# A change to a kernel

A Trainium2 kernel in Tile. Each change is traced through the code before it is run; then its result is given, and at the end why.

## The inputs

From the reference program:

~~~python
D_MODEL = 1024
BATCH = 1
SEQ = 256
DEPTH = 2
GRID_W = 64
CTX_LEN = 256
N_MIXERS = 4
GROUP_WIDTH = D_MODEL // N_MIXERS
MIX_WIDTH = N_MIXERS * GROUP_WIDTH
HEAD_DIM = 64
HGRN_HEADS = GROUP_WIDTH // HEAD_DIM
HGRN_CHUNK = 16
CONV_WIDTH = 3
RET_HEADS = GROUP_WIDTH // HEAD_DIM
RET_CHUNK = 128
ATT_Q_HEADS = GROUP_WIDTH // HEAD_DIM
ATT_KV_HEADS = 2
ATT_GROUP = ATT_Q_HEADS // ATT_KV_HEADS
KV_WIDTH = ATT_KV_HEADS * HEAD_DIM
ATT_BLOCK_Q = 128
ROPE_THETA = 10000.0
N_EXPERT_GROUPS = 4
EXPERTS_PER_GROUP = 4
N_EXPERTS = N_EXPERT_GROUPS * EXPERTS_PER_GROUP
TOP_K_IN_GROUP = 2
D_EXPERT = D_MODEL // 2
NORM_EPS = 1e-6
SPLIT_SIZES = (GROUP_WIDTH,) * 12 + (GROUP_WIDTH, KV_WIDTH, KV_WIDTH)
IN_WIDTH = 13 * GROUP_WIDTH + 2 * KV_WIDTH
kernel_name = 'hybrid_head_group_diffusion_block'
_drawn_inputs = setup_inputs
def setup_inputs(seed: int = 0) -> dict:
    key = jax.random.key(seed)
    ks = jax.random.split(key, 24)
    def nrm(k, shape, scale):
        return jax.random.normal(k, shape, jnp.float32) * scale
    ret_base_logit = jnp.log(2.0 ** (5.0 + jnp.arange(RET_HEADS, dtype=jnp.float32)) - 1.0)
    return {
        'x': nrm(ks[0], (BATCH, SEQ, D_MODEL), 1.0),
        'c': nrm(ks[1], (BATCH, D_MODEL), 1.0),
        'ctx': nrm(ks[2], (BATCH, CTX_LEN, D_MODEL), 1.0),
        'c_ctx': nrm(ks[3], (D_MODEL,), 1.0),
        'ada_w': nrm(ks[4], (DEPTH, D_MODEL, 6 * D_MODEL), 0.5 * D_MODEL ** -0.5),
        'ada_b': nrm(ks[5], (DEPTH, 6 * D_MODEL), 0.02),
        'norm_mix': 1.0 + nrm(ks[6], (DEPTH, D_MODEL), 0.02),
        'norm_ffn': 1.0 + nrm(ks[7], (DEPTH, D_MODEL), 0.02),
        'w_in': nrm(ks[8], (DEPTH, D_MODEL, IN_WIDTH), D_MODEL ** -0.5),
        'hgrn_lb_logits': nrm(ks[9], (DEPTH, 2, GROUP_WIDTH), 0.5),
        'hgrn_norm': 1.0 + nrm(ks[10], (DEPTH, GROUP_WIDTH), 0.02),
        'conv_w': nrm(ks[11], (DEPTH, CONV_WIDTH, GROUP_WIDTH), CONV_WIDTH ** -0.5),
        'ret_decay_logit': ret_base_logit + nrm(ks[12], (DEPTH, 2, RET_HEADS), 0.1),
        'ret_norm': 1.0 + nrm(ks[13], (DEPTH, GROUP_WIDTH), 0.02),
        'q_norm': 1.0 + nrm(ks[14], (DEPTH, HEAD_DIM), 0.02),
        'k_norm': 1.0 + nrm(ks[15], (DEPTH, HEAD_DIM), 0.02),
        'w_out': nrm(ks[16], (DEPTH, MIX_WIDTH, D_MODEL), MIX_WIDTH ** -0.5),
        'router_group_w': nrm(ks[17], (DEPTH, D_MODEL, N_EXPERT_GROUPS), D_MODEL ** -0.5),
        'router_group_b': nrm(ks[18], (DEPTH, N_EXPERT_GROUPS), 0.01),
        'router_expert_w': nrm(ks[19], (DEPTH, D_MODEL, N_EXPERTS), D_MODEL ** -0.5),
        'router_expert_b': nrm(ks[20], (DEPTH, N_EXPERTS), 0.01),
        'expert_w_gate': nrm(ks[21], (DEPTH, N_EXPERTS, D_MODEL, D_EXPERT), D_MODEL ** -0.5),
        'expert_w_up': nrm(ks[22], (DEPTH, N_EXPERTS, D_MODEL, D_EXPERT), D_MODEL ** -0.5),
        'expert_w_down': nrm(ks[23], (DEPTH, N_EXPERTS, D_EXPERT, D_MODEL), D_EXPERT ** -0.5),
    }
def setup_inputs(seed=0):
    import zlib
    import numpy as np
    out = dict(_drawn_inputs(seed))
    spreads = {}
    factors = {'norm_mix': 3.121,
     'norm_ffn': 4.72,
     'hgrn_norm': 8.0,
     'ret_norm': 8.0,
     'q_norm': 8.0,
     'k_norm': 8.0,
     'router_group_b': 6.995,
     'router_expert_b': 8.0}
    for name, (base, spread) in spreads.items():
        noise = np.random.default_rng([zlib.crc32(name.encode()), seed]).standard_normal(out[name].shape)
        drawn = base * np.exp(spread * noise) if base else spread * noise
        out[name] = jnp.asarray(drawn.astype(out[name].dtype))
    for name, factor in factors.items():
        out[name] = (out[name] * factor).astype(out[name].dtype)
    return out
~~~

## The kernel

This version passes the check below. Parts that the changes do not touch are left out, as marked.

~~~python
from contextlib import ExitStack
import numpy as np
import concourse.bass as bass
import concourse.tile as tile
from concourse import mybir
from concourse.bass import ds
F32 = mybir.dt.float32
F32R = mybir.dt.float32r
BF16 = mybir.dt.bfloat16
I32 = mybir.dt.int32
U8 = mybir.dt.uint8
AF = mybir.ActivationFunctionType
OP = mybir.AluOpType
AX = mybir.AxisListType
D = 1024
NX = 256
NT = 512
DEPTH = 2
KT = D // 128
NE = 16
DE = 512
EPS = 1e-6
BLOCKS = (3, 2)
NSLAB = 19
V_ADAB, V_NMIX, V_NFFN, V_LB, V_HN, V_RN, V_CONV = 0, 48, 56, 64, 72, 74, 76
V_ROUT, V_QN, V_KN, V_DEC, V_RB = 82, 338, 402, 466, 474
V_END = 494
C_ID, C_BONE, C_SEL1, C_COS, C_SIN = 0, 128, 256, 384, 448
C_SEL20, C_PAR, C_REV4, C_SLOT, C_TRI, C_MEAN = 512, 532, 534, 538, 634, 762
C_END = 794
def host_consts():
    p = np.arange(128)
    c = np.zeros((128, C_END), np.float32)
    c[:, C_ID:C_ID + 128] = np.eye(128)
    c[:, C_BONE:C_BONE + 128] = (p[:, None] // 64 == p[None, :] // 64) / 64.0
    c[:, C_SEL1:C_SEL1 + 128] = (p[:, None] % 32 == 0)
    inv = (10000.0 ** (-np.arange(16, dtype=np.float32) / np.float32(16))).astype(np.float32)
    for ch in range(2):
        t = np.arange(128) + ch * 128
        row, col = (t // 64).astype(np.float32), (t % 64).astype(np.float32)
        ang = np.concatenate([row[:, None] * inv, col[:, None] * inv], -1).astype(np.float32)
        c[:, C_COS + 32 * ch:C_COS + 32 * ch + 32] = np.cos(ang)
        c[:, C_SIN + 32 * ch:C_SIN + 32 * ch + 32] = np.sin(ang)
    c[:, C_SEL20:C_SEL20 + 20] = (p[:, None] % 32 == np.arange(20)[None, :])
    c[:64, C_PAR + 1] = 1.0
    c[64:, C_PAR] = 1.0
    c[:, C_REV4:C_REV4 + 4] = [4, 3, 2, 1]
    c[:, C_SLOT:C_SLOT + 96] = np.arange(96)
    c[:, C_TRI:C_TRI + 128] = p[:, None] < p[None, :]
    c[:, C_MEAN:C_MEAN + 32] = 1.0 / D
    m = np.zeros((128, 7, 128), np.uint8)
    for i in range(7):
        B = 1 << i
        m[:, i] = (p[:, None] // (2 * B) == p[None, :] // (2 * B)) & (p[:, None] // B != p[None, :] // B)
    return c, m
def build(tc, xT, cT, vec, cst, msk, ada, w_in, w_out, wg, wu, wd, outT, es, dbg=None, blocks=BLOCKS):
    nc = tc.nc
    dbg = dbg or {}
    V, S, G, T = nc.vector, nc.scalar, nc.gpsimd, nc.tensor
    con = es.enter_context(tc.tile_pool(name="con", bufs=1))
    slab = es.enter_context(tc.tile_pool(name="slab", bufs=NSLAB))
    wk = es.enter_context(tc.tile_pool(name="wk", bufs=2))
    psp = es.enter_context(tc.tile_pool(name="ps", bufs=8, space=bass.MemoryType.PSUM))
    cnt = [0]
    def nm(s):
        cnt[0] += 1
        return f"{s}_{cnt[0]}"
    def sl(shape, dt=F32, name="s"):
        return slab.tile([128] + list(shape), dt, name=nm(name), tag="s")
    def ps(shape=(512,), name="ps"):
        return psp.tile([128] + list(shape), F32, name=nm(name), tag="ps")
    def wt(shape, tag, dt=F32, bufs=None):
        if tag == "t":
            return wk.tile([128, 516], F32, name=nm(tag), tag=tag, bufs=8)[:, :shape[0]]
        return wk.tile([128] + list(shape), dt, name=nm(tag), tag=tag, **({"bufs": bufs} if bufs else {}))
    def tap(name, ap, idx=None):
        if name in dbg:
            nc.scalar.dma_start(dbg[name] if idx is None else dbg[name][idx], ap)
    def mm(out, lhsT, rhs, start, stop, **kw):
        T.matmul(out, lhsT, rhs, start=start, stop=stop, **kw)
    def act(out, in_, f=AF.Copy, **kw):
        S.activation(out, in_, f, **kw)
    def tt(out, a, b, op, eng=V):
        eng.tensor_tensor(out, a, b, op=op)
    cs_raw = con.tile([128, KT, 2], F32, name="cs_raw")
    nc.scalar.dma_start(cs_raw, cT)
    cb = con.tile([128, C_END], F32, name="cb")
    vb = con.tile([128, DEPTH, V_END], F32, name="vb")
    mk = con.tile([128, 7, 128], U8, name="mk")
    nc.scalar.dma_start(vb, vec)
    nc.scalar.dma_start(cb, cst)
    nc.scalar.dma_start(mk, msk)
    ident = cb[:, C_ID:C_ID + 128]
    bone = cb[:, C_BONE:C_BONE + 128]
    sel1 = cb[:, C_SEL1:C_SEL1 + 128]
    mean32 = cb[:, C_MEAN:C_MEAN + 32]
    par = cb[:, C_PAR:C_PAR + 2]
    epst = con.tile([128, 1], F32, name="epst")
    V.memset(epst, EPS)
    tri = con.tile([128, 128], BF16, name="tri")
    ones = con.tile([128, 128], BF16, name="ones")
    G.memset(ones, 1.0)
    csil = con.tile([128, KT, 32], F32, name="csil")
    G.memset(csil, 0.0)
    sg0 = con.tile([128, KT, 2], F32, name="sg0")
    act(sg0, cs_raw, AF.Sigmoid)
    tt(csil[:, :, 0:2], cs_raw, sg0, OP.mult)
    V.tensor_copy(tri, cb[:, C_TRI:C_TRI + 128])
    plan = []
    def add(src):
        plan.append(src)
    def add_layer_mix(l):
        for u in range(7):
            for h in range(2):
                add(w_in[l, u][:, 4 * h:4 * h + 4, :])
    def add_ada(l, us):
        for u in us:
            for h in range(2):
                add(ada[l, u][:, 4 * h:4 * h + 4, :])
    def add_out(l):
        for u in range(2):
            for h in range(2):
                add(w_out[l, u][:, 4 * h:4 * h + 4, :])
    def add_exp(l):
        for e in range(NE):
            for src in (wg, wu):
                r = src[l, e].rearrange("(p j) f -> p j f", j=8)
                for h in range(2):
                    add(r[:, 4 * h:4 * h + 4, :])
            r = wd[l, e].rearrange("(p j) d -> p j d", j=4)
            for h in range(2):
                add(r[:, 2 * h:2 * h + 2, :])
    add_ada(0, range(0, 4))
    add_layer_mix(0)
    add_ada(0, range(4, 6))
    add_out(0)
    add_ada(0, range(6, 12))
    add_ada(1, range(12))
    add_exp(0)
# ... lines 140 to 142 left out
    issued, taken, tiles = [0], [0], {}
    depth = [4]
    def issue(n):
        while issued[0] < min(n, len(plan)):
            i = issued[0]
            src = plan[i]
            t = sl(src.shape[1:], name="w")
            nc.sync.dma_start(t, src)
            tiles[i] = t
            issued[0] += 1
    def take():
        i = taken[0]
        issue(i + 1)
        issue(i + 1 + depth[0])
        taken[0] += 1
        return tiles.pop(i)
    mods = [con.tile([128, 48, 2], F32, name=f"mods{l}") for l in range(DEPTH)]
    def ada_unit(l, u):
        pm = ps(name="ada")
        for h in range(2):
            w = take()
            for kk in range(4):
                k = 4 * h + kk
                M = 32 if k == 0 else 2
                for c in range(4):
                    T.matmul(pm[32 * c:32 * c + M, 0:128], csil[:, k, 0:M], w[:, kk, c * 128:(c + 1) * 128],
                             start=(k == 0), stop=(k == 7), skip_group_check=True)
        sb = wt([128], "adas")
        act(sb, pm[:, 0:128])
        pt = ps(name="adaT")
        T.transpose(pt[:, 0:128], sb, ident)
        tt(mods[l][:, 4 * u:4 * u + 4, :], pt[:, 0:128].rearrange("p (c r) -> p c r", r=32)[:, :, 0:2],
           vb[:, l, V_ADAB + 4 * u:V_ADAB + 4 * u + 4][:, :, None].to_broadcast([128, 4, 2]), OP.add)
    def gains(l, scale_kind, vofs):
        a = con.tile([128, 8, 2], F32, name=nm("gain"))
        V.scalar_tensor_tensor(a, mods[l][:, 8 * scale_kind:8 * scale_kind + 8, :], 1.0,
                               vb[:, l, vofs:vofs + 8][:, :, None].to_broadcast([128, 8, 2]),
                               op0=OP.add, op1=OP.mult)
        return a
    def rms(X, n):
        pp = ps(name="ss")
        for j in range(8):
            sq = wt([512], "t")
            act(sq[:, :n], X(j)[:, :n], AF.Square)
            g = j % 4
            mm(pp[32 * g:32 * g + 32, :n], mean32, sq[:, :n], j < 4, j >= 4)
        part = wt([512], "t")
        act(part[:, :n], pp[:, :n])
        pb = ps(name="ssb")
        mm(pb[:, :n], sel1, part[:, :n], True, True)
        r = wt([512], "t")
        act(r[:, :n], pb[:, :n], AF.Sqrt, bias=epst)
        V.reciprocal(r[:, :n], r[:, :n])
        return r
    def modulated(X, r, gain, shift, j, n, out):
        xn = wt([512], "t")
        tt(xn[:, :n], X(j)[:, :n], r[:, :n], OP.mult)
        for s in range(n // NX):
            V.tensor_scalar(out[:, s * NX:(s + 1) * NX], xn[:, s * NX:(s + 1) * NX],
                            gain[:, j, s:s + 1], shift[:, j, s:s + 1], op0=OP.mult, op1=OP.add)
    def pair(tiles_):
        return lambda j: tiles_[j // 4][:, j % 4]
    def mixers(l, X):
        full = l == 0
        NQ = NT if full else NX
        NCQ = NQ // 128
# ... lines 209 to 211 left out
        shift = m[:, 0:8, :]
        r = rms(X, NT)
        hh = [sl([4, 512], F32R, "hxh") for _ in range(2)]
        hl = [sl([4, 512], F32R, "hxl") for _ in range(2)]
        for j in range(8):
            h = wt([512], "t")
            modulated(X, r, gain, shift, j, NT, h)
            act(hh[j // 4][:, j % 4], h)
            tt(hl[j // 4][:, j % 4], h, hh[j // 4][:, j % 4].bitcast(F32), OP.subtract)
        hxh, hxl = pair(hh), pair(hl)
        def project(groups):
            for h in range(2):
                w = take()
                for k2 in range(2):
                    whi = wt([2, 512], "whi", F32R, bufs=2)
                    wlo = wt([2, 512], "wlo", F32R, bufs=2)
                    src = w[:, 2 * k2:2 * k2 + 2, :]
                    act(whi, src)
                    tt(wlo, src, whi.bitcast(F32), OP.subtract, G)
                    for kk in range(2):
                        k = 4 * h + 2 * k2 + kk
# ... lines 233 to 249 left out
        def silu_of(dst, p, n):
            s = wt([512], "t")
            act(s[:, :n], p, AF.Sigmoid)
            tt(dst, p, s[:, :n], OP.mult)
# ... lines 254 to 257 left out
        Q = sl([4, NQ], name="Q")
# ... lines 259 to 262 left out
        VS = sl([2048], name="VS")
# ... lines 264 to 267 left out
        pz = [ps(name="pz") for _ in range(4)]
        project([(pz[c], 'f', c, NT) for c in range(4)])
        Fg = sl([4, 512], name="F")
        Kp = sl([4, 512], name="K")
        if not full:
            lb = con.tile([128, 2, 4], F32, name="lb")
            dl = con.tile([128, 4], F32, name="dl")
# ... lines 275 to 285 left out
        TT = sl([2048], name="T")
# ... lines 287 to 290 left out
        B = 2
        while B <= 128:
            n = 4 * (NT // B)
            tb[B] = TT[:, o:o + n].rearrange("p (h n) -> p h n", h=4)
            o += n
            B *= 2
        def a_diag(h, ap_of=None):
            base = Am[h // 2][:, h % 2]
            dims = [[512, NCQ // 2], [384, 2], [1, 128]]
            return bass.AP(tensor=base.tensor, offset=base.offset, ap=[list(base.ap[0])] + dims)
        def a_off(h):
            return Am[h // 2][:, h % 2].rearrange("p a b -> p (a b)")[:, 0:NCQ * 256].rearrange(
                "p (a r) -> p a r", r=512)[:, :, 128:384]
        def upd(dst, Bt, hs, B, fwd_hi, n0, n1):
            nb = (n1 - n0) // (2 * B)
            v = dst[:, hs, n0:n1].rearrange("p h (n two b) -> p h n two b", two=2, b=B)
            t = Bt[:, hs, n0 // B:n1 // B].rearrange("p h (n two) -> p h n two", two=2)
            for rows, hi in ((slice(0, 64), fwd_hi), (slice(64, 128), not fwd_hi)):
                x = v[rows, :, :, 1 if hi else 0, :]
                y = t[rows, :, :, 0 if hi else 1][:, :, :, None].to_broadcast([64, 2, nb, B])
                tt(x, x, y, OP.mult)
        def level(hp, i):
            hs = slice(2 * hp, 2 * hp + 2)
            if i < 0:
                for h in (2 * hp, 2 * hp + 1):
                    p = ps([NCQ, 128], name="sc")
                    for c in range(NCQ):
                        ck = slice(128 * c, 128 * c + 128)
                        mm(p[:, c], Kp[:, h, ck], Q[:, h, ck], True, True)
                    act(a_diag(h), p.rearrange("p (a b) t -> p a b t", b=2))
                tt(Q[:, hs], Q[:, hs], Fg[:, hs, :NQ], OP.mult)
                return
            B = 1 << i
            x = Qt[:, hs].rearrange("p h (n two b) -> p (h n) two b", two=2, b=B)
            y = Q[:, hs].rearrange("p h (n two b) -> p (h n) two b", two=2, b=B)
            G.tensor_tensor(x, y, par[:, None, :, None].to_broadcast([128, NQ // B, 2, B]), op=OP.mult)
            for h in (2 * hp, 2 * hp + 1):
                p = ps([NCQ, 128], name="sc")
                for c in range(NCQ):
                    sc = c if B < 128 else c
                    tcx = c if B < 128 else c ^ 1
                    mm(p[:, c], Kp[:, h, 128 * sc:128 * sc + 128], Qt[:, h, 128 * tcx:128 * tcx + 128], True, True)
                pv = p.rearrange("p (a b) t -> p a b t", b=2)
                if B < 128:
                    V.copy_predicated(a_diag(h), mk[:, i][:, None, None, :].to_broadcast([128, NCQ // 2, 2, 128]), pv)
                else:
                    act(a_off(h), p.rearrange("p (a b) t -> p a (b t)", b=2))
            if B < 128:
                upd(Q, tb[B], hs, B, True, 0, NQ)
                upd(Kp, tb[B], hs, B, False, 0, NT)
                t = tb[B][:, hs].rearrange("p h (n two) -> p h n two", two=2)
                tt(tb[2 * B][:, hs], t[:, :, :, 0], t[:, :, :, 1], OP.mult)
            else:
                upd(Q, tb[B], hs, B, True, 0, NX)
                upd(Kp, tb[B], hs, B, False, NX, NT)
                for h in (2 * hp, 2 * hp + 1):
                    p = ps([2, 256], name="xc")
                    for c in range(2):
                        mm(p[:, c], Kp[:, h, NX + 128 * c:NX + 128 * c + 128], Q[:, h, 0:NX], True, True)
                    act(Ac[:, h], p)
        for i in range(-1, 8):
            for hp in range(2):
                level(hp, i)
        def head_out(hp, p, gofs, sg, kidx):
            sq = wt([512], "t")
            act(sq[:, :NQ], p, AF.Square)
            pm = ps(name="hn")
            mm(pm[:, :NQ], bone, sq[:, :NQ], True, True)
            rs = wt([512], "t")
            act(rs[:, :NQ], pm[:, :NQ], AF.Sqrt, bias=epst)
            V.reciprocal(rs[:, :NQ], rs[:, :NQ])
            V.scalar_tensor_tensor(rs[:, :NQ], p, vb[:, l, gofs + hp:gofs + hp + 1], rs[:, :NQ],
                                   op0=OP.mult, op1=OP.mult)
            tt(mx(kidx)[:, :NQ], rs[:, :NQ], sg, OP.mult)
        pa = [ps(name="pa") for _ in range(4)]
        project([(pa[ch], 't', ch, 0, 0, 512) if (full or ch < 2) else (pa[ch][:, 256:512], 't', ch, 0, 256, 512)
                 for ch in range(4)])
        ar = sl([4, 512], name="attr")
# ... lines 369 to 410 left out
        QK = sl([3, 512], name="qkT")
        for c3 in range(3):
            p = ps(name="aT")
            nch = 4 if (full or c3 == 2) else 2
            for c in range(nch):
                T.transpose(p[:, 128 * c:128 * c + 128], an[:, c, 128 * c3:128 * c3 + 128], ident)
            act(QK[:, c3, :128 * nch], p[:, :128 * nch])
        pos = [ps(name="ao") for _ in range(2)]
        for h in range(4):
            kv = h // 2
            rows = slice(64 * kv, 64 * kv + 64)
            PA = sl([6, 256], name="PT")
            PT, PC = PA[:, 0:4], PA[:, 4:6]
            jobs = [(0, c) for c in range(2)] + ([(1, c) for c in range(2)] if full else [])
            for s, c in jobs:
                k0 = NX * s
                nk = NT - k0
                p = ps(name="as")
                mm(p[:, :nk], QK[rows, h % 2, NX * s + 128 * c:NX * s + 128 * c + 128], QK[rows, 2, k0:NT], True, True)
                st = wt([4], "ast", bufs=4)
                V.tensor_reduce(st[:, 0:1], p[:, :nk], axis=AX.X, op=OP.max)
                V.tensor_scalar(st[:, 1:2], st[:, 0:1], -0.125, None, op0=OP.mult)
                pe = wt([512], "t")
                act(pe[:, :nk], p[:, :nk], AF.Exp, scale=0.125, bias=st[:, 1:2], accum_out=st[:, 2:3])
                V.reciprocal(st[:, 3:4], st[:, 2:3])
                V.tensor_scalar(pe[:, :nk], pe[:, :nk], st[:, 3:4], None, op0=OP.mult)
                pt = ps(name="pT")
                for q in range(nk // 128):
                    T.transpose(pt[:, 128 * q:128 * q + 128], pe[:, 128 * q:128 * q + 128], ident)
                dst = (PT if s == 0 else PC)[:, :, 128 * c:128 * c + 128]
                V.tensor_copy(dst, pt[:, :nk].rearrange("p (q t) -> p q t", t=128))
# ... lines 442 to 445 left out
            if full:
                for q in range(2):
                    mm(po[orow, NX:NT], ar[:, 2 + q, 384 + 64 * kv:448 + 64 * kv], PC[:, q], q == 0, q == 1)
        for hp in range(2):
            act(mx(6 + hp)[:, :NQ], pos[hp][:, :NQ])
        pr = [ps(name="pr") for _ in range(4)]
        project([(pr[c][:, :NQ], 'f', c, NQ) for c in range(2)] + [(pr[c], 'f', c, NT) for c in (2, 3)])
        RQ = sl([4, 512], name="RQK")
        RK = RQ[:, 2:4]
# ... lines 455 to 461 left out
        RV = sl([2048], name="RV")
# ... lines 463 to 468 left out
        for hp in range(2):
# ... lines 470 to 475 left out
            if full:
                for q, s in [(2, 2), (3, 3)]:
                    for h in (2 * hp, 2 * hp + 1):
                        o = slice(64 * (h % 2), 64 * (h % 2) + 64)
                        mm(p[o, NX:NT], Vh[:, s, 64 * h:64 * h + 64], Am[h // 2][:, h % 2, q], q == 2, q == 3)
            head_out(hp, p[:, :NQ], V_HN, sgh[:, hp], hp)
        lgt = con.tile([128, 3, 8], F32, name=nm("lg"))
# ... lines 483 to 486 left out
        Dm = [sl([2, 2, 384], name="Dm") for _ in range(2)]
        rel = wt([384], "t")
        G.iota(rel, pattern=[[1, 384]], base=-128, channel_multiplier=-1, allow_small_or_imprecise_dtypes=True)
        dd = sl([5, 384], name="dd")
        V.tensor_scalar(dd[:, 0], rel, 0.0, None, op0=OP.max)
# ... lines 492 to 511 left out
        CB = sl([4, 512], name="convb")
        for c in range(2):
            act(CB[:, c, :NQ], pg[2 + c][:, :NQ])
        for hp in range(2):
            p = ps(name="ro")
            PR = {}
            for h in (2 * hp, 2 * hp + 1):
# ... lines 519 to 521 left out
                for sc in range(4):
                    n = NX if sc < 2 else NQ
                    pp = ps(name="rs")
                    mm(pp[:, :n], RK[rows, hp, 128 * sc:128 * sc + 128], RQ[rows, hp, :n], True, True)
                    off = 128 * (1 - sc % 2)
                    if sc < 2:
# ... lines 528 to 537 left out
            if full:
                for sc in (2, 3):
                    for h in (2 * hp, 2 * hp + 1):
                        o = slice(64 * (h % 2), 64 * (h % 2) + 64)
                        mm(p[o, NX:NT], Vr[:, sc, 64 * h:64 * h + 64], PR[h][sc][:, NX:NT], sc == 2, sc == 3)
            head_out(hp, p[:, :NQ], V_RN, sgr[:, hp], 4 + hp)
        pc = [ps(name="pc") for _ in range(4)]
        project([(pc[c][:, :NQ], 'f', c, NQ) for c in range(4)])
        ns = NQ // NX
        for c in range(2):
            cc = wt([512], "t")
            act(cc[:, :NQ], pc[c][:, :NQ])
            u = wt([516], "t").rearrange("p (s t) -> p s t", s=2)
            G.memset(u[:, :, 0:1], 0.0)
            G.memset(u[:, :, 257:258], 0.0)
            tt(u[:, :ns, 1:257], cc[:, :NQ].rearrange("p (s t) -> p s t", s=ns),
               pc[2 + c][:, :NQ].rearrange("p (s t) -> p s t", s=ns), OP.mult)
            y = wt([512], "t")
            yv = y[:, :NQ].rearrange("p (s t) -> p s t", s=ns)
            wv = [vb[:, l, V_CONV + 3 * c + t:V_CONV + 3 * c + t + 1] for t in range(3)]
# ... lines 558 to 565 left out
        for k in (6, 7, 0, 1, 4, 5, 2, 3):
            act(pair(mh)(k)[:, :NQ], mx(k)[:, :NQ])
            tt(pair(ml)(k)[:, :NQ], mx(k)[:, :NQ], pair(mh)(k)[:, :NQ].bitcast(F32), OP.subtract)
        return pair(mh), pair(ml)
    def out_proj(l, mh, ml, X, gate):
        NQ = NT if l == 0 else NX
        for u in range(2):
            pw = [ps(name="pw") for _ in range(4)]
            for h in range(2):
                w = take()
                for k2 in range(2):
                    whi = wt([2, 512], "whi", F32R, bufs=2)
                    wlo = wt([2, 512], "wlo", F32R, bufs=2)
                    src = w[:, 2 * k2:2 * k2 + 2, :]
                    act(whi, src)
                    tt(wlo, src, whi.bitcast(F32), OP.subtract, G)
                    for kk in range(2):
                        k = 4 * h + 2 * k2 + kk
# ... lines 584 to 588 left out
            for c in range(4):
                j = 4 * u + c
                for s in range(NQ // NX):
                    V.scalar_tensor_tensor(X(j)[:, NX * s:NX * s + NX], pw[c][:, NX * s:NX * s + NX],
                                           gate[:, j, s:s + 1], X(j)[:, NX * s:NX * s + NX],
                                           op0=OP.mult, op1=OP.add)
    def moe(l, X, gate):
        n = NT if l == 0 else NX
        nch = n // 128
        nb = blocks[l]
        cap = 32 * nb
        QS = 4 * cap
        gain = gains(l, 4, V_NFFN)
        shift = mods[l][:, 24:32, :]
        r = rms(X, n)
        H = [sl([4, n], name="H") for _ in range(2)]
# ... lines 605 to 610 left out
        for j in range(8):
            g = j % 4
            mm(pp[32 * g:32 * g + 32, :n], vb[:, l, V_ROUT + 32 * j:V_ROUT + 32 * j + 32], Hp(j), j < 4, j >= 4)
        part = wt([512], "t")
        act(part[:, :n], pp[:, :n])
        pl = ps([16, 32], name="lg")
        for c in range(nch):
            mm(pl[:, c, 0:20], part[:, 128 * c:128 * c + 128], cb[:, C_SEL20:C_SEL20 + 20], True, True)
        rw = sl([20, nch, 16], name="rw")
        lgx = con.tile([128, nch, 20], F32, name=nm("lgx"))
        tt(lgx, pl[:, 0:nch, 0:20], vb[:, l, V_RB:V_RB + 20][:, None, :].to_broadcast([128, nch, 20]), OP.add)
        gl = lgx[:, :, 0:4]
        el = lgx[:, :, 4:20]
        rev = cb[:, C_REV4:C_REV4 + 4][:, None, :].to_broadcast([128, nch, 4])
        def f(i, w=4):
            return rw[:, i, :, 0:w]
        def b4(a):
            return a.to_broadcast([128, nch, 4])
        def first_max(src, mxo, oh, tmp):
            V.tensor_reduce(mxo, src, axis=AX.X, op=OP.max)
            tt(oh, src, b4(mxo), OP.is_equal)
            tt(oh, oh, rev, OP.mult)
            V.tensor_reduce(tmp, oh, axis=AX.X, op=OP.max)
            tt(oh, oh, b4(tmp), OP.is_equal)
        gmax, tmp, ohg = f(0, 1), f(1, 1), f(2)
        first_max(gl, gmax, ohg, tmp)
# ... lines 637 to 639 left out
        gs = f(4, 1)
        V.tensor_reduce(gs, ge, axis=AX.X, op=OP.add)
        gp = f(5, 1)
        V.reciprocal(gp, gs)
        sel = rw[:, 6]
        for c in range(nch):
            tt(sel[:, c].rearrange("p (g e) -> p g e", g=4), el[:, c].rearrange("p (g e) -> p g e", g=4),
               ohg[:, c][:, :, None].to_broadcast([128, 4, 4]), OP.mult)
        ing = f(7)
        V.tensor_reduce(ing, sel.rearrange("p c (g e) -> p c e g", g=4), axis=AX.X, op=OP.add)
        m1, oh1 = f(8, 1), f(9)
        first_max(ing, m1, oh1, tmp)
        in2 = f(10)
        V.scalar_tensor_tensor(in2, oh1, -3.0e38, ing, op0=OP.mult, op1=OP.add)
        m2, oh2 = f(11, 1), f(12)
        first_max(in2, m2, oh2, tmp)
        e2 = f(13, 1)
        tt(e2, m2, m1, OP.subtract)
        act(e2, e2, AF.Exp)
        w1, w2 = f(14, 1), f(15, 1)
        V.tensor_scalar(w1, e2, 1.0, None, op0=OP.add)
        V.reciprocal(w1, w1)
        tt(w1, w1, gp, OP.mult)
        tt(w2, w1, e2, OP.mult)
        both = f(16)
        tt(both, oh1, oh2, OP.add)
        tt(oh1, oh1, b4(w1), OP.mult)
        tt(oh2, oh2, b4(w2), OP.mult)
        tt(oh1, oh1, oh2, OP.add)
        msk_, comb = rw[:, 17], rw[:, 18]
        for c in range(nch):
            og = ohg[:, c][:, :, None].to_broadcast([128, 4, 4])
            tt(msk_[:, c].rearrange("p (g e) -> p g e", g=4), og, both[:, c][:, None, :].to_broadcast([128, 4, 4]), OP.mult)
            tt(comb[:, c].rearrange("p (g e) -> p g e", g=4), og, oh1[:, c][:, None, :].to_broadcast([128, 4, 4]), OP.mult)
        tap(f"comb{l}", comb)
        mb = con.tile([128, nch, 16], BF16, name=nm("mb"))
        V.tensor_copy(mb, msk_)
        pc = ps([32, 16], name="cum")
        for c in range(nch):
            for d in range(c + 1):
                mm(pc[:, c], tri if d == c else ones, mb[:, d], d == 0, d == c)
        posm = rw[:, 19]
        V.scalar_tensor_tensor(posm, pc[:, 0:nch], 1.0, msk_, op0=OP.add, op1=OP.mult)
        V.tensor_scalar(posm, posm, -1.0, None, op0=OP.add)
        TH = [sl([2, 1024], F32R, "th") for _ in range(nch // 2)]
        TL = [sl([2, 1024], F32R, "tl") for _ in range(nch // 2)]
        for c in range(nch):
            for hf in range(2):
                p = ps(name="tp")
                for j in range(4):
                    T.transpose(p[:, 128 * j:128 * j + 128], Hp(4 * hf + j)[:, 128 * c:128 * c + 128], ident)
                fs = slice(512 * hf, 512 * hf + 512)
                act(TH[c // 2][:, c % 2, fs], p)
                tt(TL[c // 2][:, c % 2, fs], p, TH[c // 2][:, c % 2, fs].bitcast(F32), OP.subtract)
        iota = cb[:, C_SLOT:C_SLOT + cap][:, None, None, :].to_broadcast([128, nch, 4, cap])
        def gather(q):
            es_ = slice(4 * q, 4 * q + 4)
            Sh = sl([nch, QS], F32R, "S")
            Sw = sl([nch, QS], F32, "Sw")
            s4 = Sh.rearrange("p c (e s) -> p c e s", e=4)
            tt(s4, iota, posm[:, :, es_][:, :, :, None].to_broadcast([128, nch, 4, cap]), OP.is_equal)
            tt(Sw.rearrange("p c (e s) -> p c e s", e=4), s4.bitcast(F32),
               comb[:, :, es_][:, :, :, None].to_broadcast([128, nch, 4, cap]), OP.mult, G)
            Xg = [sl([4, QS], name="Xg") for _ in range(2)]
            for j in range(8):
                p = ps(name="gx")
                i = 0
                for t_ in (TH, TL):
                    for c in range(nch):
                        mm(p[:, :QS], t_[c // 2][:, c % 2].rearrange("p (f e) -> p f e", e=8)[:, :, j], Sh[:, c],
                           i == 0, i == 2 * nch - 1)
                        i += 1
                if j % 2:
                    act(Xg[j // 4][:, j % 4], p[:, :QS])
                else:
                    V.tensor_copy(Xg[j // 4][:, j % 4], p[:, :QS])
            Pq, ws = [], []
            Pt = sl([nb, n], F32R, "P")
            for r_ in range(nb):
                p = ps(name="pt")
                for c in range(nch):
                    T.transpose(p[:, 128 * c:128 * c + 128], Sw[:, c, 128 * r_:128 * r_ + 128], ident)
                P = Pt[:, r_]
                act(P, p[:, :n], AF.Sign)
                w = wt([1], f"wsl{r_}", bufs=2)
                V.tensor_reduce(w, p[:, :n], axis=AX.X, op=OP.add)
                Pq.append(P)
                ws.append(w)
            return pair(Xg), Pq, ws
        for q in range(4):
            Xq, Pq, ws = gather(q)
            W = {}
            outs = []
            for r_ in range(nb):
# ... lines 734 to 738 left out
                for pt, base in ((pg, 0), (pu, 2)):
                    for j in range(8):
                        for b in range(4):
                            o = 32 * (4 * r_ + b)
                            mm(pt[32 * b:32 * b + 32], Xq(j)[:, o:o + 32], W[eb[b]][base + j // 4][:, j % 4], j == 0, j == 7)
                hs = wt([512], "t")
                act(hs, pg, AF.Silu)
                tt(hs, hs, pu, OP.mult)
                p = ps(name="hT")
                for jj in range(4):
                    T.transpose(p[:, 128 * jj:128 * jj + 128], hs.rearrange("p (f e) -> p f e", e=4)[:, :, jj], ident)
                hT = wt([512], "t").rearrange("p (a b) -> p a b", a=4)
                act(hT, p.rearrange("p (a b) -> p a b", a=4))
                pd = [ps(name="d") for _ in range(2)]
                for nn in range(2):
                    for jj in range(4):
                        for b in range(4):
                            mm(pd[nn][32 * b:32 * b + 32], hT[:, jj, 32 * b:32 * b + 32],
                               W[eb[b]][4 + jj // 2][:, jj % 2, 512 * nn:512 * nn + 512], jj == 0, jj == 3)
                ohl = sl([2, 1024], F32R, "o")
                for nn in range(2):
                    fs = slice(512 * nn, 512 * nn + 512)
                    act(ohl[:, 0, fs], pd[nn], AF.Copy, scale=ws[r_])
                    V.scalar_tensor_tensor(ohl[:, 1, fs], pd[nn], ws[r_], ohl[:, 0, fs].bitcast(F32),
                                           op0=OP.mult, op1=OP.subtract)
                outs.append(ohl)
            for j in range(8):
                p = ps(name="sc")
                i = 0
                for r_ in range(nb):
                    for hl_ in range(2):
                        mm(p[:, :n], outs[r_][:, hl_, 128 * j:128 * j + 128], Pq[r_], i == 0, i == 2 * nb - 1)
                        i += 1
                for s in range(n // NX):
                    xs = X(j)[:, NX * s:NX * s + NX]
                    V.scalar_tensor_tensor(xs, p[:, NX * s:NX * s + NX], gate[:, j, s:s + 1], xs, op0=OP.mult, op1=OP.add)
    def load_x():
        t = [sl([4, 512], name="X") for _ in range(2)]
        for i in range(2):
            nc.scalar.dma_start(t[i], xT[:, 4 * i:4 * i + 4, :])
        return pair(t)
    X0 = load_x()
    for u in range(4):
        ada_unit(0, u)
    mh, ml = mixers(0, X0)
    X = load_x()
    for u in (4, 5):
        ada_unit(0, u)
    out_proj(0, mh, ml, X, mods[0][:, 16:24, :])
    for k in range(8):
        tap("x1", X(k), (slice(None), k))
    for u in range(6, 12):
        ada_unit(0, u)
    for u in range(12):
        ada_unit(1, u)
    moe(0, X, mods[0][:, 40:48, :])
    for k in range(8):
        tap("x2", X(k), (slice(None), k))
    mh, ml = mixers(1, X)
    out_proj(1, mh, ml, X, mods[1][:, 16:24, :])
    moe(1, X, mods[1][:, 40:48, :])
    for j in range(8):
        nc.sync.dma_start(outT[:, j], X(j)[:, :NX])
def host_arrays(i):
    f = lambda a: np.ascontiguousarray(a)
    tok = np.concatenate([i['x'][0], i['ctx'][0]], 0)
    a = {}
    a['xT'] = f(tok.T.reshape(8, 128, NT).transpose(1, 0, 2))
    a['cT'] = f(np.stack([i['c'][0], i['c_ctx']], -1).reshape(8, 128, 2).transpose(1, 0, 2))
    v = np.empty((128, DEPTH, V_END), np.float32)
    fe = lambda x: x.reshape(-1, 128).T
    lbl = i['hgrn_lb_logits'].reshape(DEPTH, 2, 4, 64).transpose(1, 3, 0, 2).reshape(128, DEPTH * 4)
    for l in range(DEPTH):
        v[:, l, V_ADAB:V_ADAB + 48] = fe(i['ada_b'][l])
        v[:, l, V_NMIX:V_NMIX + 8] = fe(i['norm_mix'][l])
        v[:, l, V_NFFN:V_NFFN + 8] = fe(i['norm_ffn'][l])
        v[:, l, V_LB:V_LB + 8] = lbl
        v[:, l, V_HN:V_HN + 2] = fe(i['hgrn_norm'][l])
        v[:, l, V_RN:V_RN + 2] = fe(i['ret_norm'][l])
        v[:, l, V_CONV:V_CONV + 6] = i['conv_w'][l].reshape(3, 2, 128).transpose(2, 1, 0).reshape(128, 6)
        r = np.zeros((128, 8, 32), np.float32)
        r[:, :, 0:4] = i['router_group_w'][l].reshape(8, 128, 4).transpose(1, 0, 2)
        r[:, :, 4:20] = i['router_expert_w'][l].reshape(8, 128, 16).transpose(1, 0, 2)
        v[:, l, V_ROUT:V_ROUT + 256] = r.reshape(128, 256)
        v[:, l, V_QN:V_QN + 64] = i['q_norm'][l][None]
        v[:, l, V_KN:V_KN + 64] = i['k_norm'][l][None]
        v[:, l, V_DEC:V_DEC + 8] = i['ret_decay_logit'][l].reshape(1, 8)
        v[:, l, V_RB:V_RB + 4] = i['router_group_b'][l][None]
        v[:, l, V_RB + 4:V_RB + 20] = i['router_expert_b'][l][None]
    a['vec'] = v
    a['cst'], a['msk'] = host_consts()
    a['ada'] = f(i['ada_w'].reshape(DEPTH, 8, 128, 12, 512).transpose(0, 3, 2, 1, 4))
    w = i['w_in']
    c = lambda s, n=256: w[:, :, s:s + n]
    z = w[:, :, 512:1024].reshape(DEPTH, D, 2, 4, 64).transpose(0, 1, 3, 2, 4).reshape(DEPTH, D, 512)
    aq = w[:, :, 3072:3328].reshape(DEPTH, D, 4, 64)[:, :, [0, 2, 1, 3]].reshape(DEPTH, D, 256)
    cols = [c(0), c(256), z, aq, c(3328), c(2048), c(2304), c(2560), c(1024), c(2816), c(1280), c(1536), c(1792)]
    a['w_in'] = f(np.concatenate(cols, -1).reshape(DEPTH, 8, 128, 7, 512).transpose(0, 3, 2, 1, 4))
    a['w_out'] = f(i['w_out'].reshape(DEPTH, 8, 128, 2, 512).transpose(0, 3, 2, 1, 4))
    a['wg'], a['wu'], a['wd'] = f(i['expert_w_gate']), f(i['expert_w_up']), f(i['expert_w_down'])
    return a
_ORDER = ['xT', 'cT', 'vec', 'cst', 'msk', 'ada', 'w_in', 'w_out', 'wg', 'wu', 'wd']
def kernel(**inputs):
    import concourse.bacc as _bacc
    import concourse.tile as _tile
    from concourse.bass_utils import run_bass_kernel_spmd as _run
    host = host_arrays({k: np.asarray(v) for k, v in inputs.items()})
    nc = _bacc.Bacc("TRN2", target_bir_lowering=False, num_devices=1)
    arrays, args = {}, []
    for name in _ORDER:
        a = host[name]
        arrays[f"in_{name}_dram"] = a
        args.append(nc.dram_tensor(f"in_{name}_dram", a.shape, mybir.dt.from_np(a.dtype), kind="ExternalInput").ap())
    args.append(nc.dram_tensor("out_0_dram", (128, 8, NX), F32, kind="ExternalOutput").ap())
    with _tile.TileContext(nc) as tc, ExitStack() as es:
        build(tc, *args, es)
    r = _run(nc, [arrays], core_ids=[0])
    got = np.asarray(r.results[0]["out_0_dram"])
    return np.ascontiguousarray(got.transpose(1, 0, 2).reshape(D, NX).T)[None]
~~~

## The check

Each version is built for the chip and then run in the instruction-level simulator with its race detector on. The run must end, and the outputs must be finite and agree with the reference within bounds. A version can fail by a data race, a semaphore race, a deadlock, NaN or inf, wrong values, a read of memory that it has not written, or a refusal by the build. The simulator fills memory that was never written with NaN and refuses most reads of bytes that still belong to an earlier tile. Tile gives a tile its slot at its first write; tiles of one tag take their slots in the order in which the code first writes them, while other ready work may be reordered; a deadlock over slots is found when the kernel is built.

## Change 1, to the kernel above

~~~diff
--- before.py
+++ after.py
@@ -27,7 +27,8 @@
 V_END = 494
 C_ID, C_BONE, C_SEL1, C_COS, C_SIN = 0, 128, 256, 384, 448
 C_SEL20, C_PAR, C_REV4, C_SLOT, C_TRI, C_MEAN = 512, 532, 534, 538, 634, 762
-C_END = 794
+C_LEV = 794
+C_END = 922
 def host_consts():
     p = np.arange(128)
     c = np.zeros((128, C_END), np.float32)
@@ -48,12 +49,10 @@
     c[:, C_SLOT:C_SLOT + 96] = np.arange(96)
     c[:, C_TRI:C_TRI + 128] = p[:, None] < p[None, :]
     c[:, C_MEAN:C_MEAN + 32] = 1.0 / D
-    m = np.zeros((128, 7, 128), np.uint8)
-    for i in range(7):
-        B = 1 << i
-        m[:, i] = (p[:, None] // (2 * B) == p[None, :] // (2 * B)) & (p[:, None] // B != p[None, :] // B)
-    return c, m
-def build(tc, xT, cT, vec, cst, msk, ada, w_in, w_out, wg, wu, wd, outT, es, dbg=None, blocks=BLOCKS):
+    x = p[:, None] ^ p[None, :]
+    c[:, C_LEV:C_LEV + 128] = np.where(x > 0, np.floor(np.log2(np.maximum(x, 1))), -1)
+    return c
+def build(tc, xT, cT, vec, cst, ada, w_in, w_out, wg, wu, wd, outT, es, dbg=None, blocks=BLOCKS):
     nc = tc.nc
     dbg = dbg or {}
     V, S, G, T = nc.vector, nc.scalar, nc.gpsimd, nc.tensor
@@ -89,7 +88,8 @@
     mk = con.tile([128, 7, 128], U8, name="mk")
     nc.scalar.dma_start(vb, vec)
     nc.scalar.dma_start(cb, cst)
-    nc.scalar.dma_start(mk, msk)
+    for i in range(7):
+        V.tensor_scalar(mk[:, i], cb[:, C_LEV:C_LEV + 128], float(i), None, op0=OP.is_equal)
     ident = cb[:, C_ID:C_ID + 128]
     bone = cb[:, C_BONE:C_BONE + 128]
     sel1 = cb[:, C_SEL1:C_SEL1 + 128]
@@ -100,6 +100,8 @@
     tri = con.tile([128, 128], BF16, name="tri")
     ones = con.tile([128, 128], BF16, name="ones")
     G.memset(ones, 1.0)
+    onec = con.tile([128, 1], F32, name="onec")
+    G.memset(onec, 1.0)
     csil = con.tile([128, KT, 32], F32, name="csil")
     G.memset(csil, 0.0)
     sg0 = con.tile([128, KT, 2], F32, name="sg0")
@@ -681,6 +683,15 @@
         posm = rw[:, 19]
         V.scalar_tensor_tensor(posm, pc[:, 0:nch], 1.0, msk_, op0=OP.add, op1=OP.mult)
         V.tensor_scalar(posm, posm, -1.0, None, op0=OP.add)
+        ovc = rw[:, 0]
+        V.tensor_scalar(rw[:, 1], posm, float(cap), None, op0=OP.is_ge)
+        tt(ovc, rw[:, 1], comb, OP.mult)
+        novr = wt([1], "novr")
+        V.tensor_reduce(novr, rw[:, 1], axis=AX.XY, op=OP.add)
+        pf = ps(name="nov")
+        mm(pf[0:1, 0:1], novr, onec, True, True)
+        flag = con.tile([1, 1], I32, name=nm("flag"))
+        V.tensor_copy(flag, pf[0:1, 0:1])
         TH = [sl([2, 1024], F32R, "th") for _ in range(nch // 2)]
         TL = [sl([2, 1024], F32R, "tl") for _ in range(nch // 2)]
         for c in range(nch):
@@ -772,6 +783,52 @@
                 for s in range(n // NX):
                     xs = X(j)[:, NX * s:NX * s + NX]
                     V.scalar_tensor_tensor(xs, p[:, NX * s:NX * s + NX], gate[:, j, s:s + 1], xs, op0=OP.mult, op1=OP.add)
+        rv = nc.values_load(flag[0:1, 0:1], min_val=0, max_val=2 * NT)
+        with tc.If(rv > 0):
+            hx = sl([2, 1024], name="fh")
+            wb = [sl([2048], name="fw") for _ in range(2)]
+            hs, hT, wc = wt([512], "t"), wt([512], "t"), wt([1], "novr")
+            pa, pb, pd = ps(name="fa"), ps(name="fb"), [ps(name="fd") for _ in range(2)]
+            with tc.For_i(0, NE, 1) as e:
+                for c in range(nch):
+                    tt(hx[:, 0], TH[c // 2][:, c % 2].bitcast(F32), TL[c // 2][:, c % 2].bitcast(F32), OP.add)
+                    hv = hx[:, 0].rearrange("p (f e) -> p f e", e=8)
+                    for hf in range(2):
+                        for j in range(4):
+                            T.transpose(pd[hf][:, 128 * j:128 * j + 128], hv[:, :, 4 * hf + j], ident)
+                        V.tensor_copy(hx[:, 1, 512 * hf:512 * hf + 512], pd[hf])
+                    for w_, p in ((wg, pa), (wu, pb)):
+                        src = w_[l, ds(e, 1)].rearrange("a (p j) f -> p (a j) f", j=8)
+                        for hf in range(2):
+                            w = wb[hf].rearrange("p (j f) -> p j f", j=4)
+                            nc.sync.dma_start(w, src[:, 4 * hf:4 * hf + 4, :])
+                            for j in range(4):
+                                k = 4 * hf + j
+                                mm(p, hx[:, 1, 128 * k:128 * k + 128], w[:, j], k == 0, k == 7)
+                    act(hs, pa, AF.Silu)
+                    tt(hs, hs, pb, OP.mult)
+                    for jj in range(4):
+                        T.transpose(pa[:, 128 * jj:128 * jj + 128], hs.rearrange("p (f e) -> p f e", e=4)[:, :, jj], ident)
+                    V.tensor_copy(hT, pa)
+                    src = wd[l, ds(e, 1)].rearrange("a (p j) d -> p (a j) d", j=4)
+                    for hf in range(2):
+                        w = wb[hf].rearrange("p (j d) -> p j d", j=2)
+                        nc.sync.dma_start(w, src[:, 2 * hf:2 * hf + 2, :])
+                        for j in range(2):
+                            jj = 2 * hf + j
+                            for nn in range(2):
+                                mm(pd[nn], hT[:, 128 * jj:128 * jj + 128], w[:, j, 512 * nn:512 * nn + 512], jj == 0, jj == 3)
+                    V.tensor_copy(wc, ovc[:, c, ds(e, 1)])
+                    for nn in range(2):
+                        V.tensor_scalar(hx[:, 0, 512 * nn:512 * nn + 512], pd[nn], wc, None, op0=OP.mult)
+                    s = c // 2
+                    for hf, p in ((0, pa), (1, pb)):
+                        for j in range(4):
+                            o = 512 * hf + 128 * j
+                            T.transpose(p[:, 128 * j:128 * j + 128], hx[:, 0, o:o + 128], ident)
+                            xs = X(4 * hf + j)[:, 128 * c:128 * c + 128]
+                            V.scalar_tensor_tensor(xs, p[:, 128 * j:128 * j + 128], gate[:, 4 * hf + j, s:s + 1], xs,
+                                                   op0=OP.mult, op1=OP.add)
     def load_x():
         t = [sl([4, 512], name="X") for _ in range(2)]
         for i in range(2):
@@ -826,7 +883,7 @@
         v[:, l, V_RB:V_RB + 4] = i['router_group_b'][l][None]
         v[:, l, V_RB + 4:V_RB + 20] = i['router_expert_b'][l][None]
     a['vec'] = v
-    a['cst'], a['msk'] = host_consts()
+    a['cst'] = host_consts()
     a['ada'] = f(i['ada_w'].reshape(DEPTH, 8, 128, 12, 512).transpose(0, 3, 2, 1, 4))
     w = i['w_in']
     c = lambda s, n=256: w[:, :, s:s + n]
@@ -837,7 +894,7 @@
     a['w_out'] = f(i['w_out'].reshape(DEPTH, 8, 128, 2, 512).transpose(0, 3, 2, 1, 4))
     a['wg'], a['wu'], a['wd'] = f(i['expert_w_gate']), f(i['expert_w_up']), f(i['expert_w_down'])
     return a
-_ORDER = ['xT', 'cT', 'vec', 'cst', 'msk', 'ada', 'w_in', 'w_out', 'wg', 'wu', 'wd']
+_ORDER = ['xT', 'cT', 'vec', 'cst', 'ada', 'w_in', 'w_out', 'wg', 'wu', 'wd']
 def kernel(**inputs):
     import concourse.bacc as _bacc
     import concourse.tile as _tile
~~~

### Trace

1. The hunks in order.
- Constants: `C_LEV = 794`, `C_END = 922`, so `cb` grows by 128 floats (512 bytes a partition).
- `host_consts` stores an XOR level table and returns only `c`; `msk` leaves the signature of `build`.
- The DMA into `mk` becomes seven `V.tensor_scalar` writes.
- `onec` [128,1] is new and is set by `G.memset`.
- After `posm`, `rw` rows 0 and 1 are rewritten; `novr` (tag "novr"), `pf` (tag "ps") and `flag` (I32) are new.
- After the q loop: `values_load`, `tc.If`, `tc.For_i`, three "s" tiles, two "t" tiles, one more "novr" and four "ps" tiles.
- Host: `a['cst'] = host_consts()`, and `_ORDER` loses `'msk'`.

2. Mask values. Old level i holds where p and q share a block of 2B but not a block of B, so the top set bit of p^q is bit i. New: `floor(log2(x))`. For p=0, q=1, x=1 gives 0. For p=5, q=6, x=3 gives 1: the old test has 5//4 == 6//4 and 5//2 != 6//2, level 1. For p=0, q=127, x=127 gives 6. On the diagonal x=0 gives -1, in no mask. Powers of two have exact logs, and no integer up to 127 rounds up to the next one. The masks are equal, 0 or 1 in U8. The seven writes follow `nc.scalar.dma_start(cb, cst)` in the code, and Tile records that read after write, so `cb` has landed first. All of `mk[:, 0..6]` is written.

3. Arguments. `_ORDER` is now xT, cT, vec, cst, ada, w_in, w_out, wg, wu, wd, then outT, and the signature has the same order. `c[:, C_LEV:C_LEV + 128]` ends at 922, inside `C_END`. No printed line still reads `msk`.

4. Are rows 0 and 1 of `rw` still wanted? Row 0 was `gmax`, row 1 was `tmp`. `tmp` is last read in `first_max(in2, m2, oh2, tmp)`, before this. `gmax` is not named after the left-out lines 637 to 639, and those precede the overwrite. Both rows are written at full width [128,nch,16]: `is_ge` fills row 1, and the multiply by `comb` (row 18) fills row 0. The later `gather` reads `posm` (row 19) and `comb`, both untouched.

5. Count. A selected token has `posm` equal to its rank, an unselected one -1. The main path matches slots 0 to cap-1 through `iota`, so `is_ge cap` picks exactly the missed choices. The reduce over XY gives [128,1]. `mm(pf[0:1, 0:1], novr, onec, True, True)` contracts 128 partitions, M=1, N=1; `onec` was set at the top. The sum is at most 2*512 = 1024, which is `max_val=2 * NT`. VectorE copies PSUM to an I32 tile in SBUF, a legal read and write.

6. Slab slots, the main suspicion: does keeping TH, TL and `rw` alive to the fallback run out of 19? In q=0, 1, 2 of layer 0 they are already alive across the expert loops, because the next `gather` reads them: X 2, `rw` 1, TH and TL 4, Xg 2, Pt 1, ten in all, beside weights and `outs`. In q=3 the last read used to be in `gather(3)`; now the same ten stay. The demand of q=3 rises to that of q=2, which the passing code already builds, with the next plan entries in the place of the next experts' weights. The exact weight timing lies in left-out lines 734 to 738, and nothing is concluded from them.

7. At the `If` the live "s" tiles in layer 0 are X 2, `rw` 1, TH/TL 4, and at most 4 prefetched weights with the printed `depth = [4]`: 11. `hx` and two `wb` make 14. `outs`, Xg and Pt have their last readers before the block. In layer 1 nch=2, so TH/TL are 2 and nothing is left in the plan; the total is lower. PSUM: four tiles of eight, and the earlier ones are all evacuated by printed reads. "t": two of eight. "novr": `novr` then `wc` is two of two, and `novr` is released after its matmul anyway.

8. Loop body, c=0, any e. `hx[:, 0]` = TH+TL, tokens by 1024 features. `hv[:, :, k]` picks features 8f+k, and its transpose lands at columns 128k of `hx[:, 1]`. The weights `(p j) f` with j=8 give row 8p+j, the same permutation. `wb` holds 4*512 = 2048 floats. Groups into `pa` and `pb` start at k=0 and stop at k=7, in separate banks. For k=4..7 `wb[1]` serves; reuse of `wb` by wu and then wd is a write after read on one tile, which Tile tracks.

9. Down half. The hidden values are transposed with e=4 into `pa`, after `act(hs, pa, AF.Silu)` has read it (write after read, tracked), and copied to `hT`. `wd` rows 4p+jj match. `wb` viewed as j=2 is 2*1024. `pd[nn]` gets start at jj=0, stop at jj=3, one bank each. `pd` earlier held the transposes, already copied out; the start flag overwrites them, as the Trainium skill's PSUM page says of the first matmul of a group. Were groups interleaved in one bank? `pd[0]` and `pd[1]` alternate, but each has its own bank.

10. Result. `wc` takes column e of `ovc`, `hx[:, 0]` gets the weighted output in natural feature order, and block 4hf+j transposes onto X of the same index at tokens 128c. For c=3, s=1 picks the context gate; for c=0, s=0. In layer 1 only c=0,1 run. The last `scalar_tensor_tensor` has one PSUM tensor input (`p`) and one from SBUF (`xs`), within the PSUM page's limit of one.

11. Is anything read unwritten? `hx[:, 1]` is filled in both halves before the matmuls; `pa`, `hs`, `hT`, `wc` are all written in the body ahead of their reads. If the flag is 0 the whole block is skipped, and no tile first written inside it is read after it. X is written before the block and only updated in it, so both branches leave it valid.

12. Does the build accept the dynamic slice `wg[l, ds(e, 1)].rearrange("a (p j) f -> p (a j) f", j=8)`? Axis a has size 1, so the merged axis keeps the stride of j; the shape becomes [128,8,512] and its half [128,4,512] equals that of `w`. `ds` is imported. The partitions come from dim 0 on the SBUF side. That the builder merges a size-1 axis is the least supported point, though nothing printed denies it.

13. Space: slab 19*8192 = 155648, "t" 8*2064 = 16512, whi and wlo 16384, the constants about 12000: near 201 KB of about 212,800 bytes, and growth is about 600 bytes. Hidden tags keep this from being a total, but the growth is small.

14. Weighing: no fault was found. The riskiest new access is the late read of TH and TL in the fallback, closed by `gather(q)` already holding them across the earlier expert loops and by `NSLAB = 19` against 14 at the `If`. What remains is the builder's treatment of the nested `If` and `For_i`, and slot pressure in unseen lines. The forecast is a pass.

Verdict before the run: it passes the check (chance of passing: 77 in 100).

### Result

The version passed the check.

## Why change 1 passed

A near version deadlocked:

~~~text
DeadlockException: Deadlock detected!
Tile whi_949_6403 (needed by I-6405, InstActivation from kernel.py::82) is waiting for a slot of tag 'whi' of pool 'wk' (bufs=2); all of that tag's slots are held by whi_944_6321, whi_946_6361.
Tile fh_828_5875 (needed by I-5862, BassTileConditionalBlock from kernel.py::788) is waiting for a slot of tag 's' of pool 'slab' (bufs=20); only 10 of that tag's slots are held (by X_353_2230, X_354_2231, rw_509_3414, th_516_3483, th_517_3484, tl_518_3485, tl_519_3486, w_809_5654, w_810_5656, w_811_5658), but this control-flow block can't start until as many are free as its body uses.
[cut]
~~~

From that version to this one (the hunks that bear on the fault; 5 others are left out):

~~~diff
--- before.py
+++ after.py
@@ -22,5 +22,5 @@
 EPS = 1e-6
 BLOCKS = (3, 2)
-NSLAB = 20
+NSLAB = 19
 V_ADAB, V_NMIX, V_NFFN, V_LB, V_HN, V_RN, V_CONV = 0, 48, 56, 64, 72, 74, 76
 V_ROUT, V_QN, V_KN, V_DEC, V_RB = 82, 338, 402, 466, 474
@@ -784,40 +784,34 @@
                     xs = X(j)[:, NX * s:NX * s + NX]
                     V.scalar_tensor_tensor(xs, p[:, NX * s:NX * s + NX], gate[:, j, s:s + 1], xs, op0=OP.mult, op1=OP.add)
-        tc.no_sync_barrier()
         rv = nc.values_load(flag[0:1, 0:1], min_val=0, max_val=2 * NT)
         with tc.If(rv > 0):
+            hx = sl([2, 1024], name="fh")
+            wb = [sl([2048], name="fw") for _ in range(2)]
+            hs, hT, wc = wt([512], "t"), wt([512], "t"), wt([1], "novr")
+            pa, pb, pd = ps(name="fa"), ps(name="fb"), [ps(name="fd") for _ in range(2)]
             with tc.For_i(0, NE, 1) as e:
                 for c in range(nch):
-                    hx = sl([2, 1024], name="fh")
                     tt(hx[:, 0], TH[c // 2][:, c % 2].bitcast(F32), TL[c // 2][:, c % 2].bitcast(F32), OP.add)
                     hv = hx[:, 0].rearrange("p (f e) -> p f e", e=8)
                     for hf in range(2):
-                        p = ps(name="ft")
                         for j in range(4):
-                            T.transpose(p[:, 128 * j:128 * j + 128], hv[:, :, 4 * hf + j], ident)
-                        V.tensor_copy(hx[:, 1, 512 * hf:512 * hf + 512], p)
-                    pgu = []
-                    for w_ in (wg, wu):
+                            T.transpose(pd[hf][:, 128 * j:128 * j + 128], hv[:, :, 4 * hf + j], ident)
+                        V.tensor_copy(hx[:, 1, 512 * hf:512 * hf + 512], pd[hf])
+                    for w_, p in ((wg, pa), (wu, pb)):
                         src = w_[l, ds(e, 1)].rearrange("a (p j) f -> p (a j) f", j=8)
-                        p = ps(name="fg")
                         for hf in range(2):
-                            w = sl([4, 512], name="fw")
+                            w = wb[hf].rearrange("p (j f) -> p j f", j=4)
                             nc.sync.dma_start(w, src[:, 4 * hf:4 * hf + 4, :])
                             for j in range(4):
                                 k = 4 * hf + j
                                 mm(p, hx[:, 1, 128 * k:128 * k + 128], w[:, j], k == 0, k == 7)
-                        pgu.append(p)
-                    hs = wt([512], "t")
-                    act(hs, pgu[0], AF.Silu)
-                    tt(hs, hs, pgu[1], OP.mult)
-                    p = ps(name="fT")
+                    act(hs, pa, AF.Silu)
+                    tt(hs, hs, pb, OP.mult)
                     for jj in range(4):
-                        T.transpose(p[:, 128 * jj:128 * jj + 128], hs.rearrange("p (f e) -> p f e", e=4)[:, :, jj], ident)
-                    hT = wt([512], "t")
-                    V.tensor_copy(hT, p)
-                    pd = [ps(name="fd") for _ in range(2)]
+                        T.transpose(pa[:, 128 * jj:128 * jj + 128], hs.rearrange("p (f e) -> p f e", e=4)[:, :, jj], ident)
+                    V.tensor_copy(hT, pa)
                     src = wd[l, ds(e, 1)].rearrange("a (p j) d -> p (a j) d", j=4)
                     for hf in range(2):
-                        w = sl([2, 1024], name="fw")
+                        w = wb[hf].rearrange("p (j d) -> p j d", j=2)
                         nc.sync.dma_start(w, src[:, 2 * hf:2 * hf + 2, :])
                         for j in range(2):
@@ -825,11 +819,9 @@
                             for nn in range(2):
                                 mm(pd[nn], hT[:, 128 * jj:128 * jj + 128], w[:, j, 512 * nn:512 * nn + 512], jj == 0, jj == 3)
-                    wc = wt([1], "novr")
                     V.tensor_copy(wc, ovc[:, c, ds(e, 1)])
                     for nn in range(2):
                         V.tensor_scalar(hx[:, 0, 512 * nn:512 * nn + 512], pd[nn], wc, None, op0=OP.mult)
                     s = c // 2
-                    for hf in range(2):
-                        p = ps(name="fo")
+                    for hf, p in ((0, pa), (1, pb)):
                         for j in range(4):
                             o = 512 * hf + 128 * j
~~~

The place most likely to break is slot supply at `with tc.If(rv > 0):`. By the near version's message, the block "can't start until as many are free as its body uses". That rule comes from the message.

In the near version `sl(...)` stood inside `for c in range(nch)`: one `hx` and six `fw` a trip, 28 calls in layer 0. The pool had 20 slots and ten were held (two X, one rw, four th/tl, three w). The ten free ones did not suffice. How the builder counts a body (all calls or a peak) is not printed. Meanwhile `whi_949` waited behind `whi_944` and `whi_946`. Likely these belong to later projection work whose release stood behind the block. The message is cut before it shows the cycle.

In the passing version the tiles are created once, above `tc.For_i`: `hx = sl([2, 1024], name="fh")` and `wb = [sl([2048], name="fw") for _ in range(2)]`. The body then uses three slots of tag "s", and 19 less the ten held in the message leaves nine. The PSUM tiles are likewise four in all, `pa`, `pb` and two `pd`. The near version also had `tc.no_sync_barrier()`, which is gone here. No run separates its effect from the slot count.

On a chip. No chip run of this version is shown, and a pass in the simulator leaves that open.

The trace in hindsight. Step 7 decided it: 11 tiles of "s" live at the `If`, plus three, makes 14 of 19. The message shows ten held in the near version, three of them weights, so the allowance of four was on the safe side. 

Step 7 reached the right number without the rule that the block waits for all its body's slots at once. It also did not ask whether later work could hold slots or `whi` tiles that the block waits behind, which is how the near version failed.

The pass settles step 12 (the merge of the size-1 axis with `ds(e, 1)`) and step 13's space doubt. Step 6 notes that the weight timing lies in left-out lines and concludes nothing from them.

To carry over. When a `tc.If` or `tc.For_i` body creates pool tiles, count every slot that the body uses per tag against those free when the block starts, with prefetched weights and long-lived tiles counted as held, and see whether later work can hold slots while it waits behind the block.
